# A change to a kernel

A Trainium2 kernel in Tile. Each change is traced through the code before it is run; then its result is given, and at the end why.

## The inputs

From the reference program:

~~~python
D_MODEL = 2048
BATCH = 1
SEQ = 256
DEPTH = 1
GRID_W = 64
GM_GROUPS = 8
GM_HEAD = 128
GM_WIDTH = GM_GROUPS * GM_HEAD
CHUNK = 128
NA_HEADS = 16
NA_HEAD_DIM = 64
NA_WIDTH = NA_HEADS * NA_HEAD_DIM
NA_KR = 8
NA_KC = 16
N_BRANCH = 2
IN_COLS = 2 * GM_WIDTH + 3 * NA_WIDTH + N_BRANCH * D_MODEL
D_FF = 5504
CONV_W = 3
RMS_EPS = 1e-6
LN_EPS = 1e-5
NEG_INF = -1e30
kernel_name = "hybrid_gmlp_natten_convffn_encoder"
_drawn_inputs = setup_inputs
def setup_inputs(seed: int = 0) -> dict:
    key = jax.random.key(seed)
    ks = jax.random.split(key, 17)
    f32 = jnp.float32
    n = lambda k, s: jax.random.normal(k, s, f32)
    return {
        "x": n(ks[0], (BATCH, SEQ, D_MODEL)),
        "norm_mix": 1.0 + 0.1 * n(ks[1], (DEPTH, D_MODEL)),
        "w_in": n(ks[2], (DEPTH, D_MODEL, IN_COLS)) * D_MODEL ** -0.5,
        "gm_ln_g": 1.0 + 0.1 * n(ks[3], (DEPTH, GM_WIDTH)),
        "gm_ln_b": 0.01 * n(ks[4], (DEPTH, GM_WIDTH)),
        "gm_w_s": n(ks[5], (DEPTH, GM_GROUPS, CHUNK, CHUNK)) * CHUNK ** -0.5,
        "gm_b_s": 1.0 + 0.1 * n(ks[6], (DEPTH, GM_GROUPS, CHUNK)),
        "na_rpb": 0.5 * n(ks[7], (DEPTH, NA_HEADS, 2 * NA_KR - 1, 2 * NA_KC - 1)),
        "w_branch": n(ks[8], (DEPTH, GM_WIDTH + NA_WIDTH, D_MODEL)) * GM_WIDTH ** -0.5,
        "w_out": n(ks[9], (DEPTH, D_MODEL, D_MODEL)) * D_MODEL ** -0.5,
        "norm_ffn": 1.0 + 0.1 * n(ks[10], (DEPTH, D_MODEL)),
        "w_up": n(ks[11], (DEPTH, D_MODEL, 2 * D_FF)) * D_MODEL ** -0.5,
        "conv_k": n(ks[12], (DEPTH, CONV_W, 2 * D_FF)) * CONV_W ** -0.5,
        "conv_b": 0.01 * n(ks[13], (DEPTH, 2 * D_FF)),
        "w_down": n(ks[14], (DEPTH, D_FF, D_MODEL)) * D_FF ** -0.5,
        "norm_final": 1.0 + 0.1 * n(ks[15], (D_MODEL,)),
    }
def setup_inputs(seed=0):
    import zlib
    import numpy as np
    out = dict(_drawn_inputs(seed))
    spreads = {}
    factors = {'gm_ln_b': 8.0, 'conv_b': 8.0}
    for name, (base, spread) in spreads.items():
        noise = np.random.default_rng([zlib.crc32(name.encode()), seed]).standard_normal(out[name].shape)
        drawn = base * np.exp(spread * noise) if base else spread * noise
        out[name] = __import__('jax').numpy.asarray(drawn.astype(out[name].dtype))
    for name, factor in factors.items():
        out[name] = (out[name] * factor).astype(out[name].dtype)
    return out
~~~

## The kernel

This version passes the check below. Parts that the changes do not touch are left out, as marked.

~~~python
from contextlib import ExitStack
import concourse.bass as bass
import concourse.tile as tile
from concourse import mybir
from concourse._compat import with_exitstack
from concourse.masks import make_identity
F32 = mybir.dt.float32
F32R = mybir.dt.float32r
AF = mybir.ActivationFunctionType
OP = mybir.AluOpType
AX = mybir.AxisListType
PSUM = bass.MemoryType.PSUM
T = 256
D = 2048
NT = T // 128
KD = D // 128
GMW = 1024
GMG = 8
HEADS = 16
NAW = 1024
DFF = 5504
NF = DFF // 128
IN_COLS = 2 * GMW + 3 * NAW + 2 * D
U0, V0, Q0, K0, VA0, GA0, GB0 = 0, 1024, 2048, 3072, 4096, 5120, 7168
RPB_R, RPB_C = 15, 31
NEG = -1e30
ROWS = T // 64
NBLK = 4
WIN = 32
WIN0 = (0, 8, 24, 32)
UNION = 40
HPG = 4
RUN = (ROWS - 1) * RPB_C + WIN
RMS_EPS = 1e-6
LN_EPS = 1e-5
LOAD_AHEAD = 7
SPLIT_AHEAD = 3
WAKE = (9, 8)
V_QUADS, V_ORDER = ((5, 6), (0, 1, 6, 7, 8, 9, 10, 11, 12, 13, 2, 3, 4, 5, 14, 15))
VA_QUADS, VA_ORDER = ((2, 4, 6), (6, 7, 0, 1, 2, 3, 10, 11, 4, 5, 14, 15, 12, 13, 8, 9))
X_TURN = ((0, 0), (3, 1), (1, 2), (4, 2), (5, 3), (2, 4), (6, 6), (7, 9))
SPLIT_TO = (3, 4, 4, 7, 8, 8, 11, 12, 12)
STATS_AT, NORM_AT, LN_AT, WS_AT, LATE_AT, ATTN_AT = (7, 15, 31, 31, 33, 2)
LOAD_WS, LOAD_LN, LOAD_LATE = (13, (21, 16, 17), 14)
GELU_AT = (21, 18)
X_SUMS = ((1, 3, 4), (2, 6, 9), (6, 18, 19))
GATE_PAIRS = (2, 4, 6)
GATE_QUADS = ((2, 4, 6), (1, 3, 5))
GATE_ORDER = (tuple(range(16)), (0, 1, 4, 5, 2, 3, 8, 9, 6, 7, 12, 13, 10, 11, 14, 15))
OUT_PAIRS = (3, 5)
OUT_QUADS = ((3, 5), (1, 3))
# ... lines 52 to 58 stand in the diff
    nc = tc.nc
    ctx.enter_context(tc.manual_schedule())
    def pool(name, side="left", bufs=1, space=None):
        kw = {} if space is None else {"space": space}
        st = ExitStack()
        p = st.enter_context(tc.tile_pool(name=name, bufs=bufs, side=side, reuse_waits="tile", **kw))
        return p, st
    def keep(name, side="left", bufs=1, space=None):
        p, st = pool(name, side, bufs, space)
        ctx.push(st)
        return p
    psum = keep("psum", bufs=8, space=PSUM)
    const = keep("const")
    wpool = keep("weights")
    tmp = keep("tmp")
    hpool = keep("hT")
    ypool, y_st = pool("yT", "right")
    junk = tmp.tile([128, 512], F32, name="junk")
    def bank():
        return psum.tile([128, 512], F32, name="bank")
    pieces = []
    def plan(src, row0, nk, blocks):
        first = len(pieces)
        for k in range(0, nk, 2):
            pieces.append((src, row0 + k * 128, min(2, nk - k), blocks, 128 * src.shape[-1]))
        return first
    def plan_wide(src, row0, order, c0):
        first = len(pieces)
        for k in order:
            pieces.append((src, row0 + k * 128, 2, (c0, 512, 1, 0), 512))
        return first
    raw, split_t = {}, {}
    whole, units = {}, {}
# ... lines 92 to 94 left out
    def load_to(n):
        while n_loaded[0] < min(n, len(pieces)):
# ... lines 97 to 101 left out
            src, r0, kn, (c0, cn, nb, cs), step = pieces[i]
            w = wpool.tile([128, 2, 512], F32, name="wraw", bufs=LOAD_AHEAD)
            ld = src.shape[-1]
            if i == 0:
                for k in range(kn):
                    nc.sync.dma_start(w[:, k, :cn], src[r0:r0 + 128, c0 + k * step:c0 + k * step + cn])
            elif nb == 1:
                nc.sync.dma_start(
                    w[:, :kn, :cn],
                    bass.AP(tensor=src.tensor, offset=src.offset + r0 * ld + c0,
                            ap=[[ld, 128], [step, kn], [1, cn]]))
            else:
                for b in range(nb):
                    nc.sync.dma_start(
                        w[:, :kn, b * cn:(b + 1) * cn],
                        bass.AP(tensor=src.tensor, offset=src.offset + r0 * ld + c0 + b * cs,
# ... lines 118 to 121 left out
    def split_to(n):
        while n_split[0] < min(n, len(pieces)):
            i = n_split[0]
            n_split[0] += 1
            src, r0, kn, (c0, cn, nb, cs), step = pieces[i]
            w = raw.pop(i)
# ... lines 128 to 146 left out
    def at(i, f):
        tasks.setdefault(i, []).append(f)
    cur = [0]
    def run_tasks(i):
        while tasks.get(i):
            tasks[i].pop(0)()
    def begin(i):
        cur[0] = i
# ... lines 155 to 164 left out
    def natural(src, row0, nk, c0, cn, acts, done):
        n0 = plan(src, row0, nk, (c0, cn, 1, 0))
        return ("nat", n0, nk, cn, acts, done)
    def stationary(src, row0, nk, c0, cn, nb, cs, acts, done):
        n0 = plan(src, row0, nk, (c0, cn, nb, cs))
        return ("ws", n0, nk, cn * nb, acts, done)
    def spread_products(g, ps, i, h, l):
        kind, n0, nk, m, acts, done = g
        k0 = 2 * (i - n0)
        def high(k):
            for b, p in enumerate(ps):
                nc.tensor.matmul(p, h[:, k - k0, b * 128:(b + 1) * 128], acts(k), start=k == 0, stop=k == nk - 1)
        def low(k):
            for b, p in enumerate(ps):
                nc.tensor.matmul(p[:, :T], l[:, k - k0, b * 128:(b + 1) * 128], acts(k)[:, 0, :],
# ... lines 180 to 185 left out
        if len(lows) == 4 or last:
            while lows:
                lows.pop(0)()
        if last:
            high(nk - 1)
    def products(g, ps, i, b, h, l):
        kind, n0, nk, m, acts, done = g
        k0 = 2 * (i - n0)
        for kk in range(min(2, nk - k0)):
            k = k0 + kk
            a = acts(k)
            st, sp = k == 0, k == nk - 1
            p = ps[b][:, :m]
            xh = a[:, 0, b * 128:(b + 1) * 128]
            xl = a[:, 1, b * 128:(b + 1) * 128]
            nc.tensor.matmul(p, xh, h[:, kk, :m], start=st, stop=False)
            nc.tensor.matmul(p, xl, h[:, kk, :m], start=False, stop=False)
            nc.tensor.matmul(p, xh, l[:, kk, :m], start=False, stop=sp)
    lows = []
    def run_group(g, by_block=0):
        kind, n0, nk, m, acts, done = g
        nblk = NT if kind == "nat" else m // 128
        n1 = n0 + (nk + 1) // 2
        ps = None
        for i in range(n0, n1 - by_block):
            begin(i)
            h, l = split_t.pop(i)
            if ps is None:
                ps = [bank() for _ in range(nblk)]
            if kind == "ws":
                spread_products(g, ps, i, h, l)
                continue
            for b in range(nblk):
                products(g, ps, i, b, h, l)
        if not by_block:
            done(ps, n1)
            return
        for b in range(nblk):
            for i in range(n1 - by_block, n1):
                if b == 0:
# ... lines 226 to 232 stand in the diff
            i = n0 + 2 * q
# ... lines 234 to 248 stand in the diff
        at(j, lambda: act_sums_split(box, room, name))
    def triple(p, x, h, l, st, sp):
        xh, xl = x
# ... lines 252 to 290 stand in the diff
        P = C = None
        def x_of(k, t):
            a = acts(k)
            return a[:, 0, t * 128:(t + 1) * 128], a[:, 1, t * 128:(t + 1) * 128]
        def plain(i, t, c):
            h, l = split_t[i]
            triple(C[t][c], x_of(order[i - n0], t), h[:, c], l[:, c], i == n0, i == n1 - 1)
        for i in range(n0, n1 - tail):
            begin(i)
            q, r = divmod(i - n0, 2)
            if C is None:
                c = [bank() for _ in range(4)]
                C = [c[:2], c[2:]]
            if q not in quads:
                for t, c in ((0, 0), (0, 1), (1, 0), (1, 1)) if i > 1 else ((0, 0), (1, 0), (0, 1), (1, 1)):
                    plain(i, t, c)
                split_t.pop(i)
                continue
            st, sp = q == quads[0], q == quads[-1]
            k, k1 = order[2 * q:2 * q + 2]
            if r == 0:
                if st:
                    P = [bank() for _ in range(4)]
                (h0, l0), (h1, l1) = split_t[i], split_t[i + 1]
                triple(P[0], x_of(k, 0), h0[:, 0], l0[:, 0], st, sp)
                triple(C[0][0], x_of(k1, 0), h1[:, 0], l1[:, 0], False, False)
                triple(C[0][1], boxes[q]["acts"]["s"][3], h1[:, 1], l1[:, 1], False, False)
                split_t.pop(i)
# ... lines 319 to 327 stand in the diff
        if not tail:
            done[1](C, n1)
            return
        for t in range(NT):
            for c in range(2):
                for i in range(n1 - tail, n1):
                    if t == 0 and c == 0:
                        begin(i)
                    plain(i, t, c)
                done[1](C, t, c)
    def finish_tasks():
        i = cur[0] + 1
        while any(tasks.values()):
            run_tasks(i)
            i += 1
    ident = const.tile([128, 128], F32)
    make_identity(nc, ident)
    xin, xin_st = pool("xin")
    xs = xin.tile([128, NT, D], F32)
    def load_x(c0, n):
        nc.sync.dma_start(xs[:, :, c0:c0 + n],
                          bass.AP(tensor=x.tensor, offset=x.offset + c0, ap=[[D, 128], [128 * D, NT], [1, n]]))
    def rows(src, off, n):
        return bass.AP(tensor=src.tensor, offset=src.offset + off, ap=[[128, n], [1, 128]])
    def vec_T(name, src, off, n, dst, queue=None):
        t = xin.tile([n, 128], F32, name=name)
        def load():
            (queue or nc.sync).dma_start(t, rows(src, off, n))
        def go():
            p = bank()
            nc.tensor.transpose(p[:, :n], t, ident[:n, :n])
            nc.vector.tensor_copy(dst, p[:, :n])
        return load, go
    gmix = const.tile([128, KD], F32)
    gffn = const.tile([128, KD], F32)
    ck = const.tile([128, 4, 2 * NF], F32)
# ... lines 364 to 366 left out
    def load_ws():
        nc.sync.dma_start(ws_raw, bass.AP(tensor=w_s.tensor, offset=w_s.offset,
# ... lines 369 to 379 left out
    late = [vec_T("gf_rows", norm_ffn, 0, KD, gffn)]
    for j in range(3):
        late.append(vec_T(f"ck_rows{j}", conv_k, j * 2 * DFF, 2 * NF, ck[:, j, :]))
    late.append(vec_T("cb_rows", conv_b, 0, 2 * NF, ck[:, 3, :]))
# ... lines 384 to 404 left out
    def split_pair(p, dsts, gs):
        for kk in range(2):
            nc.scalar.activation(dsts[kk][:, 0, :], p[:, kk * T:(kk + 1) * T], AF.Copy,
                                 scale=1.0 if gs is None else gs[:, kk:kk + 1])
        for kk in range(2):
            hi, lo, v = dsts[kk][:, 0, :].bitcast(F32), dsts[kk][:, 1, :], p[:, kk * T:(kk + 1) * T]
            if gs is None:
                nc.vector.tensor_sub(lo, v, hi)
            else:
                nc.vector.scalar_tensor_tensor(lo, v, gs[:, kk:kk + 1], hi, op0=OP.mult, op1=OP.subtract)
    def split_plain(p, dst):
        nc.scalar.activation(dst[:, 0, :], p, AF.Copy)
        nc.vector.tensor_sub(dst[:, 1, :], p, dst[:, 0, :].bitcast(F32))
    def new_pair(p, name):
        t = p.tile([128, 2, 2, T], F32R, name=name)
        pair_of[p, name] = t
        return [t[:, kk] for kk in range(2)]
    xT, pair_of = [], {}
    for c in range(KD // 2):
        xT += new_pair(hpool, f"h{c}")
    x_pairs = [pair_of[hpool, f"h{c}"] for c in range(KD // 2)]
    def x_chunk(c):
        p = bank()
        for kk in range(2):
            k = c * 2 + kk
            for t in range(NT):
                nc.tensor.transpose(p[:, kk * T + t * 128:kk * T + (t + 1) * 128],
                                    xs[:, t, k * 128:(k + 1) * 128], ident)
        split_pair(p, xT[2 * c:2 * c + 2], gmix[:, 2 * c:2 * c + 2])
    yT = []
    first_rooms = ("t13", "t24", "h13", "h24", "l13", "l24", "s0", "s1", "s2")
    def first_room(name, dt):
        return ypool.tile([128, 2, 512], dt, name=f"y{first_rooms.index('t13' if name == 'f' else name)}")
    def open_y():
        for k in range(KD // 2):
            yT.extend(new_pair(ypool, f"y{k}"))
        ypool.tile([128, Y_GAP // 4], F32, name="gap")
    groups = []
    st1 = {}
    gm_pool = {}
    def post_sums(P, x, spare):
# ... lines 446 to 459 stand in the diff
            gm_pool["v4"] = [[v[t][:, c * 512:(c + 1) * 512] for c in range(2)] for t in range(NT)]
            post_sums(P, gm_pool["v4"], junk)
        at(i + 1, go)
    def ev_v(ps, i):
        add_sums(ps, gm_pool["v4"])
        su = gm_pool["sum"] = const.tile([128, NT], F32, name="vsum")
        def gelu(t):
            v = gm_pool["v"][t]
            nc.scalar.activation(v, v, AF.Gelu_apprx_tanh, scale=st1["r"][:, t:t + 1], accum_out=su[:, t:t + 1])
        for t in range(NT):
            at(GELU_AT[t], lambda t=t: gelu(t))
        at(LN_AT, ln_stats)
    def ln_stats():
        i = cur[0]
        nm = const.tile([128, NT], F32, name="nmu")
        s2 = const.tile([128, NT], F32, name="vs2")
        s4 = const.tile([128, NT, 2], F32, name="vs4")
        nr = const.tile([128, NT], F32, name="nmr")
        su = gm_pool["sum"]
        nc.vector.tensor_scalar(nm, su, -1.0 / GMW, None, op0=OP.mult)
        box = {}
        def squares(t):
            for c in range(2):
                nc.scalar.activation(junk, gm_pool["v"][t][:, c * 512:(c + 1) * 512], AF.Square,
                                     bias=nm[:, t:t + 1], accum_out=s4[:, t, c:c + 1])
        def scale():
            nc.vector.tensor_add(s2, s4[:, :, 0], s4[:, :, 1])
            box["r"] = rstd("ln", s2, GMW, LN_EPS)
            nc.vector.tensor_mul(nr, nm, box["r"])
        def normal(t):
            v = gm_pool["v"][t]
            nc.scalar.activation(v, v, AF.Identity, scale=box["r"][:, t:t + 1], bias=nr[:, t:t + 1])
# ... lines 492 to 501 left out
    def ev_u(j):
        def done(ps, i):
# ... lines 504 to 506 left out
            us = combine(ps)
# ... lines 508 to 515 left out
        return done
    def combine(ps):
        outs = []
        bs = []
        for p in ps:
# ... lines 521 to 526 left out
    def mix(g):
# ... lines 528 to 535 left out
        split_plain(y, yT[g])
    at_pool = {}
    def ev_va_sums(P, i):
        def go():
            va = at_pool["va"] = [first_room(n, F32) for n in ("t13", "t24")]
            at_pool["va4"] = [[v[:, c] for c in range(2)] for v in va]
            post_sums(P, at_pool["va4"], junk)
        at(i + 1, go)
    def ev_va(ps, i):
        add_sums(ps, at_pool["va4"])
# ... lines 546 to 549 left out
        def windows(r):
            for b in range(NBLK):
                c0 = (r % 2) * 64 + WIN0[b]
                nc.gpsimd.dma_start(at_pool["v"][r * WIN:(r + 1) * WIN, b, :],
                                    va[r // 2][c0:c0 + WIN].rearrange("p a b -> p (a b)"))
# ... lines 555 to 562 left out
    def ev_qk(j):
        def done(ps, i):
            a = combine(ps)
            rows_of = (slice(0, 64), slice(64, 128))
            def spread(b):
# ... lines 568 to 573 left out
                for s in range(2):
                    own, oth = rows_of[s], rows_of[1 - s]
                    qs = A.tile([128, T], F32R, name=f"qs{s}")
                    ks = A.tile([128, T], F32R, name=f"ks{s}")
                    nc.scalar.activation(packed(qs[own]), in_blocks(q[own]), AF.Copy)
                    nc.scalar.activation(ks[own], k[own], AF.Copy)
                    nc.scalar.activation(ks[oth], k[own], AF.Copy)
                    nc.vector.tensor_sub(packed(qs[oth]), in_blocks(q[own]), packed(qs[own]).bitcast(F32))
                    nc.vector.tensor_sub(KL[s][own], k[own], ks[own].bitcast(F32))
# ... lines 583 to 588 left out
        return done
    def bias_start(i, g):
        A = at_pool["p"]
        runs = []
        def load(b, r):
# ... lines 594 to 596 left out
            nc.gpsimd.dma_start(
                runs[t][half * 64 + r:half * 64 + 64:ROWS, :, :RUN],
                bass.AP(tensor=rpb.tensor,
                        offset=rpb.offset + (g * HPG * RPB_R + ROWS + r) * RPB_C + WIN0[b] - 16 * b,
                        ap=[[1, 16], [RPB_R * RPB_C, HPG], [1, RUN]]))
        def keep_window(b):
            t, half = divmod(b, 2)
            own = slice(half * 64, (half + 1) * 64)
            bias = at_pool["bias", g][own, t]
            low = {0: 7, NBLK - 1: 23}.get(b, 15)
            high = {0: 22, NBLK - 1: 38}.get(b, 30)
# ... lines 608 to 610 left out
            def select(dst, src, n, side):
                sign, base, k0, k1 = side
                nc.gpsimd.affine_select(out=dst[:, :, k0:k1], in_=src[:, :, k0:k1] if src is dst else src,
                                        pattern=[[0, n], [4 * sign, k1 - k0]], compare_op=OP.is_ge, fill=NEG,
                                        base=base + 4 * sign * k0, channel_multiplier=sign)
            for h in range(HPG):
                run = runs[t][own, h]
                select(bias[:, h].rearrange("p (i k) -> p i k", k=WIN),
                       bass.AP(tensor=run.tensor, offset=run.offset, ap=[run.ap[0], [RPB_C, ROWS], [1, WIN]]),
# ... lines 620 to 631 left out
    def attend(hp, i):
        A = at_pool["p"]
        box = {}
        def scores():
            Q, K, KL = at_pool.pop(("qk", hp))
            pp = [bank() for _ in range(2)]
            for s in range(2):
                for t in range(NT):
                    o = pp[s][:, t * ROWS * UNION:(t + 1) * ROWS * UNION].rearrange("p (r c) -> p r c", r=ROWS)
                    c, k0 = slice(t * 128, (t + 1) * 128), WIN0[2 * t]
                    for n, k in enumerate((K[s], KL[s])):
# ... lines 643 to 646 left out
            for s in range(2):
                for half in range(2):
                    own = slice(half * 64, (half + 1) * 64)
                    v = pp[s][own, :NT * ROWS * UNION].rearrange("p (t r c) -> p t r c", t=NT, c=UNION)
                    nc.vector.scalar_tensor_tensor(
                        sc[own, s].rearrange("p t (r c) -> p t r c", c=WIN), v[:, :, :, half * 8:half * 8 + WIN], 0.125,
                        bias[own, :, (2 * hp + s) % HPG].rearrange("p t (r c) -> p t r c", c=WIN),
# ... lines 654 to 657 left out
            box.update(p=sc, mx=mx, sm=sm)
            if hp % 2 and hp < HEADS // 2 - 1:
                bias_start(cur[0] + 1, hp // 2 + 1)
        def soft():
            sc, mx, sm = box["p"], box["mx"], box["sm"]
# ... lines 663 to 667 left out
        def weigh():
            sc, sm = box["p"], box["sm"]
# ... lines 670 to 672 left out
        def turn():
            sc = box["p"]
# ... lines 675 to 681 left out
            box["pT"] = pT
        def apply():
            pT = box["pT"]
# ... lines 685 to 691 left out
            at_pool["done"] = at_pool.get("done", 0) + 1
# ... lines 693 to 698 left out
        at(i + 5, turn)
# ... lines 700 to 703 left out
    def ev_gate(br, j):
        def done(ps, i):
# ... lines 706 to 708 left out
            for t in range(NT):
                nc.scalar.activation(g[:, t, :], ps[t], AF.Sigmoid, scale=st1["r"][:, t:t + 1])
        return done
    def ev_gate_sums(br):
        def done(P, i):
            def go():
                gate_tile(br)
                mg["x", br] = [[mg["t", br][:, t, c * 512:(c + 1) * 512] for c in range(2)] for t in range(NT)]
                post_sums(P, mg["x", br], junk)
            at(i + 1, go)
        return done
    def ev_gate_wide(br):
        def done(ps, i):
            g = mg["t", br]
            add_sums(ps, mg["x", br])
# ... lines 724 to 729 left out
        return done
    def ev_branch(br, j):
        def done(ps, i):
            g = mg[br, j]
            for t in range(NT):
                nc.vector.tensor_mul(g[:, t, :], ps[t], g[:, t, :])
            if br == 1:
                for t in range(NT):
                    nc.vector.tensor_add(g[:, t, :], g[:, t, :], mg[0, j][:, t, :])
                at(i + 2, lambda: turn_m(j))
        return done
    def open_m(half):
        p, mg["m_st", half] = pool(f"mT{half}")
        for c in range(half * 4, half * 4 + 4):
            mg["mT"] += new_pair(p, f"m{c}")
            mg["pairs"].append(pair_of[p, f"m{c}"])
    mg["mT"], mg["pairs"] = [], []
    def turn_m(j):
        if j == 2:
            open_m(1)
        g = mg[1, j]
        for k2 in range(2):
            p = bank()
            for kk in range(2):
                c = k2 * 2 + kk
                for t in range(NT):
                    nc.tensor.transpose(p[:, kk * T + t * 128:kk * T + (t + 1) * 128],
                                        g[:, t, c * 128:(c + 1) * 128], ident)
            k = j * 4 + k2 * 2
            split_pair(p, mg["mT"][k:k + 2], None)
    rs = {}
    def ev_sums(j, room):
        def done(P, i):
            x2 = rs["x2"]
            p1, p5, p6, p7 = P
            x11, x12, x21, x22 = (x2[:, t, c * 512:(c + 1) * 512] for t in range(2) for c in (j, j + 1))
            m = {}
            def first_half():
                ab, cd = room("t13", F32), room("t24", F32)
# ... lines 769 to 782 stand in the diff
    def load_residual(j):
        nc.gpsimd.dma_start(rs["x2"][:, :, j * 512:(j + 1) * 512],
                            bass.AP(tensor=x.tensor, offset=x.offset + j * 512,
                                    ap=[[D, 128], [128 * D, NT], [1, 512]]))
    def ev_out(g):
        def done(ps, i):
            x2 = rs["x2"]
            for t in range(NT):
                for c in range(2):
                    v = x2[:, t, (2 * g + c) * 512:(2 * g + c + 1) * 512]
                    nc.vector.tensor_add(v, ps[t][c], v)
            def squares(j):
                for t in range(NT):
                    nc.scalar.activation(junk, x2[:, t, j * 512:(j + 1) * 512], AF.Square,
                                         accum_out=rs["ss"][:, t, j:j + 1])
            for c in range(2):
                at(i + TURN_X2[g] + c, lambda j=2 * g + c: turn_x2(j))
                at(i + 3 + c, lambda j=2 * g + c: squares(j))
            if g == 1:
                at(i + 5, norm2)
        return done
    def norm2():
        s = const.tile([128, NT], F32, name="ss2")
        nc.vector.tensor_reduce(s, rs["ss"], axis=AX.X, op=OP.add)
        r = rstd("n2", s, D, RMS_EPS)
        at(cur[0] + 3, lambda: rs.__setitem__("rb", bcast_cols(r)))
    def turn_x2(j):
        x2 = rs["x2"]
        for k2 in range(2):
            p = bank()
            for kk in range(2):
                c = j * 4 + k2 * 2 + kk
                for t in range(NT):
                    nc.tensor.transpose(p[:, kk * T + t * 128:kk * T + (t + 1) * 128],
                                        x2[:, t, c * 128:(c + 1) * 128], ident)
            k = j * 4 + k2 * 2
            rs["h", k], rs["h", k + 1] = new_pair(hpool, f"h{k // 2}")
            split_pair(p, (rs["h", k], rs["h", k + 1]), gffn[:, k:k + 2])
    ff = {}
    def ev_up(f0, nb):
# ... lines 823 to 828 stand in the diff
                u = tmp.tile([128, T], F32, name="ta", bufs=6)
                nc.vector.tensor_add(u, p[:, :T], t)
                a.append(u)
            def conv(b):
                c = []
                for u, ch in ((a[b], f0 + b), (a[n + b], NF + f0 + b)):
                    nc.vector.tensor_mul(u, u, rs["rb"])
                    v = ff["p"].tile([128, T], F32, name="tc", bufs=4)
                    nc.scalar.activation(v, u, AF.Identity, scale=ck[:, 1, ch:ch + 1], bias=ck[:, 3, ch:ch + 1])
                    c.append((u, v, ch))
                for u, v, ch in c:
                    nc.vector.scalar_tensor_tensor(v[:, 1:], u[:, :T - 1], ck[:, 0, ch:ch + 1], v[:, 1:],
                                                   op0=OP.mult, op1=OP.add)
                    nc.vector.scalar_tensor_tensor(v[:, :T - 1], u[:, 1:], ck[:, 2, ch:ch + 1], v[:, :T - 1],
                                                   op0=OP.mult, op1=OP.add)
                at(cur[0] + 1, lambda: gate(b, c[0][1], c[1][1]))
            def gate(b, g, v):
# ... lines 846 to 851 stand in the diff
        return done
    fin = {}
    def add_down(p, t, j):
        x2 = rs["x2"]
        c = slice(j * 512, (j + 1) * 512)
        nc.vector.tensor_add(x2[:, t, c], p, x2[:, t, c])
    def square_columns(t, j):
        nc.scalar.activation(junk, rs["x2"][:, t, j * 512:(j + 1) * 512], AF.Square,
                             accum_out=fin["ss"][:, t, j:j + 1])
    def scale_columns(t, j):
        c = rs["x2"][:, t, j * 512:(j + 1) * 512]
        nc.vector.tensor_mul(c, c, fin["g", j])
    def ev_down(ps, i):
        for j in range(2):
            for t in range(NT):
                add_down(ps[t][j], t, j)
        def squares(j):
            for t in range(NT):
                square_columns(t, j)
        def columns(j):
            for t in range(NT):
                scale_columns(t, j)
            fin["load"]()
        for j in range(2):
            at(i + 2 + j, lambda j=j: squares(j))
            at(i + 4 + j, lambda j=j: columns(j))
    def finish_start():
        fin["part"] = const.tile([128, NT], F32, name="part")
        nc.vector.tensor_reduce(fin["part"], fin["ss"][:, :, 0:2], axis=AX.X, op=OP.add)
        nc.vector.tensor_scalar(fin["part"], fin["part"], 1.0 / D, RMS_EPS, op0=OP.mult, op1=OP.add)
    def finish(ps, t, c):
        x2 = rs["x2"]
        add_down(ps[t][c], t, 2 + c)
# ... lines 885 to 913 left out
                (nc.scalar if n == 3 else nc.sync).dma_start(out[0, t * 128:(t + 1) * 128, cuts[n]:cuts[n + 1]],
                                                             x2[:, t, cuts[n]:cuts[n + 1]])
        if t:
            write()
        else:
            fin["out"] = write
    w_in2 = w_in[0]
    w_br, w_o, w_u, w_d = w_branch[0], w_out[0], w_up[0], w_down[0]
    xt = lambda k: xT[k]
    s_room = {}
    def sums_room(name, dt):
        return s_room["p"].tile([128, 2, 512], dt, name=name)
    def odd_room(name, dt):
        return s_room["odd"].tile([128, 2, 512], dt, name=name)
    first_sums = {2 * q: {} for q, _, _ in X_SUMS}
    g_v = wide(w_in2, 0, V_ORDER, V0, xt, V_QUADS, first_room, (ev_v_sums, ev_v), first_sums,
               odd_room)
    g_va = wide(w_in2, 0, VA_ORDER, VA0, xt, VA_QUADS, first_room, (ev_va_sums, ev_va), first_sums)
    for n, (q, i, j) in enumerate(X_SUMS):
        sum_acts_at(i, j, first_sums[2 * q], lambda q=q: x_pairs[q],
                    lambda name, dt, i=i: first_room("s2" if name == "f" and i < 9 else name, dt), f"s{n}")
    g_u = [stationary(w_in2, 0, KD, U0 + j * 512, 512, 1, 0, xt, ev_u(j)) for j in range(2)]
    def g_qk(j):
        return stationary(w_in2, 0, KD, Q0 + j * 256, 256, 2, K0 - Q0, xt, ev_qk(j))
    def g_gate(br, j):
        return natural(w_in2, 0, KD, (GA0, GB0)[br] + j * 512, 512, xt, ev_gate(br, j))
    def g_branch(br, j):
        return natural(w_br, br * 1024, 8, j * 512, 512, lambda k: yT[br * 8 + k], ev_branch(br, j))
    g_at = [g_qk(0), g_gate(0, 0), g_qk(1), g_gate(1, 0), g_qk(2), g_gate(0, 1), g_qk(3), g_gate(1, 1),
            g_branch(0, 0), g_branch(0, 1)]
    g_m = [g_branch(1, 0), g_branch(1, 1)]
    x_sums, m_sums = ({2 * q: {} for q in qs} for qs in (GATE_PAIRS, OUT_PAIRS))
    g_gw = [wide(w_in2, 0, GATE_ORDER[br], (GA0, GB0)[br] + 1024, xt, GATE_QUADS[br], sums_room,
# ... lines 947 to 953 stand in the diff
    for n, q in enumerate(OUT_PAIRS):
        i = g_o[0][1] + 3 + 3 * n
        sum_acts_at(i, i + 1, m_sums[2 * q], lambda q=q: mg["pairs"][q], sums_room, f"s{n}")
    g_up = []
# ... lines 958 to 968 stand in the diff
    at(0, lambda: x_chunk(0))
    at(0, lambda: first["rest"]())
    at(0, lambda: keep_awake(WAKE[1]))
    for c, i in X_TURN[1:]:
        at(i, lambda c=c: x_chunk(c))
    xsq = const.tile([128, NT, 4], F32)
    def x_stats(c, t):
        nc.scalar.activation(junk, xs[:, t, c * 512:(c + 1) * 512], AF.Square, accum_out=xsq[:, t, c:c + 1])
    def x_norm():
        s = const.tile([128, NT], F32, name="ss1")
        nc.vector.tensor_reduce(s, xsq, axis=AX.X, op=OP.add)
        r = rstd("n1", s, D, RMS_EPS)
        st1["r"] = r
    for n in range(8):
        at(STATS_AT + n, lambda n=n: x_stats(*divmod(n, 2)))
    at(NORM_AT, x_norm)
    at(LATE_AT, lambda: st1.__setitem__("rb", bcast_cols(st1["r"])))
    G, G_st = pool("gmlp", "right")
    gm_pool["p"] = G
    gm_pool["wsT"] = G.tile([128, GMG, 128], F32, name="wsT")
    gm_pool["g"] = G.tile([128, GMW], F32, name="lng")
    gm_pool["b"] = G.tile([128, GMW], F32, name="lnb")
    gm_pool["bs"] = G.tile([128, GMG, 128], F32, name="bsb")
    preload[LOAD_WS] = [load_ws]
    for n, (dst, src) in enumerate(((gm_pool["g"], ln_g), (gm_pool["b"], ln_b),
                                    (gm_pool["bs"].rearrange("p a b -> p (a b)"), b_s))):
        preload[LOAD_LN[n]] = [lambda dst=dst, src=src: nc.sync.dma_start(
            dst, bass.AP(tensor=src.tensor, offset=src.offset, ap=[[0, 128], [1, GMW]]))]
    def turn_ws(h):
        p = bank()
        for g in range(4):
            nc.tensor.transpose(p[:, g * 128:(g + 1) * 128], ws_raw[:, h * 4 + g, :], ident)
# ... lines 1001 to 1003 left out
    preload[LOAD_LATE] = [ld for ld, _ in late]
    for n, (_, f) in enumerate(late):
        at(LATE_AT + n // 2, f)
    def open_attn():
        xin_st.close()
        A, at_pool["st"] = pool("attn")
# ... lines 1010 to 1016 left out
    s_room["odd"], odd_st = pool("odd")
# ... lines 1018 to 1023 left out
    G_st.close()
    mg["p"], mg_st = pool("merge", "right")
    for g in g_at[1:]:
        run_group(g)
    run_group(g_m[0])
    assert at_pool["done"] == HEADS // 2
    at_pool["st"].close()
    open_m(0)
    s_room["p"], s_st = pool("sums")
    for g in g_m[1:]:
        run_group(g)
    for g in g_gw:
        run_wide(g)
    s_st.close()
    for g in g_m2:
        run_group(g)
    rs["ss"] = const.tile([128, NT, 4], F32, name="ss_2")
    def open_x2():
        mg_st.close()
        y_st.close()
        xp, xp_st = pool("x2", "right")
        ctx.push(xp_st)
        rs["x2"] = xp.tile([128, NT, D], F32, name="x2")
        s_room["p"], s_room["st"] = pool("sums")
        for j in range(4):
            load_residual(j)
    at(g_o[0][1] + 2, open_x2)
    for g in g_o:
        run_wide(g)
    s_room["st"].close()
    for half in (1, 0):
        mg["m_st", half].close()
    fa, fa_st = pool("act")
# ... lines 1057 to 1062 stand in the diff
    at(g_up[0][1] + 3, open_conv)
    for g in g_up:
        run_group(g)
    def open_fin():
        fc["st"].close()
        fin["p"], fin_st = pool("fin", "right")
        ctx.push(fin_st)
        for _ in range(2):
            load_fin()
    fin["ss"] = const.tile([128, NT, 4], F32, name="ss_3")
    at(g_dn[0][1] + 6, open_fin)
    def load_fin():
        j = fin["next"] = fin.get("next", -1) + 1
        fin["g", j] = fin["p"].tile([128, 512], F32, name="gfin", bufs=2)
        nc.gpsimd.dma_start(fin["g", j], bass.AP(tensor=norm_final.tensor, offset=norm_final.offset + j * 512,
                                                 ap=[[0, 128], [1, 512]]))
    fin["load"] = load_fin
    at(g_dn[1][1] + 20, sqrt_ready)
    at(g_dn[1][1] + 24, finish_start)
    run_wide(g_dn[0])
    run_wide(g_dn[1], SPLIT_AHEAD + 1)
    finish_tasks()
_INS = ['x', 'norm_mix', 'w_in', 'gm_ln_g', 'gm_ln_b', 'gm_w_s', 'gm_b_s', 'na_rpb', 'w_branch', 'w_out',
        'norm_ffn', 'w_up', 'conv_k', 'conv_b', 'w_down', 'norm_final']
_OUTS = [((1, 256, 2048), 'float32')]
def kernel(**inputs):
    import numpy as _np
    import concourse.bacc as _bacc
    import concourse.tile as _tile
    from concourse import mybir as _mybir
    from concourse.bass_utils import run_bass_kernel_spmd as _run
    nc = _bacc.Bacc("TRN2", target_bir_lowering=False, num_devices=1, dynamic_dma_scratch_size=4096)
    arrays, args = {}, []
# ... lines 1096 to 1099 left out
    for i, (shape, dtype) in enumerate(_OUTS):
# ... lines 1101 to 1105 left out
    got = tuple(r.results[0][f"out_{i}_dram"] for i in range(len(_OUTS)))
    return got[0]
~~~

## The check

Each version is built for the chip and then run in the instruction-level simulator with its race detector on. The run must end, and the outputs must be finite and agree with the reference within bounds. A version can fail by a data race, a semaphore race, a deadlock, NaN or inf, wrong values, a read of memory that it has not written, or a refusal by the build. The simulator fills memory that was never written with NaN and refuses most reads of bytes that still belong to an earlier tile. Tile gives a tile its slot at its first write; tiles of one tag take their slots in the order in which the code first writes them, while other ready work may be reordered; a deadlock over slots is found when the kernel is built. The race detector takes semaphore waits and drains, with what follows from them, as order. Queue order serves between TensorE's matmuls and transposes, except in the row-tile case below; on another engine it does not order a compute instruction's write after an earlier compute instruction's read, whatever the distance. It also counts as data races, when nothing orders them, two engines on one PSUM bank and 32-partition quadrant, reads included; two matmuls from different row tiles of one tiling mode into one bank and quadrant; and two Pool instructions in which different Q7 cores both read or both write the same 16 partitions, the cores being counted from each operand's start partition. A wait on an engine's compute instruction covers its earlier compute instructions. Most reads of SBUF or PSUM bytes last written under another tensor's name are refused, padding included.

## Change 1, to the kernel above

~~~diff
--- before.py
+++ after.py
@@ -52,7 +52,8 @@
 OUT_ORDER = (tuple(range(16)), (0, 1, 6, 7, 2, 3, 10, 11, 4, 5, 8, 9, 12, 13, 14, 15))
 TURN_X2 = (13, 1)
 Y_GAP = 224
-DOWN_QUADS = ((2, 4, 6, 8, 10, 12, 14, 16, 18), (3, 5, 7, 9, 11, 13, 15, 17))
+DOWN_PAIRS = (3, 5, 7, 8, 10, 12, 13, 15, 16, 18, 19)
+DOWN_QUADS = (DOWN_PAIRS, (1, 3, 5, 7, 8, 10, 12, 13, 15, 17, 18))
 @with_exitstack
 def trunk_kernel(ctx, tc, x, norm_mix, w_in, ln_g, ln_b, w_s, b_s, rpb, w_branch, w_out,
                  norm_ffn, w_up, conv_k, conv_b, w_down, norm_final, out):
@@ -226,7 +227,7 @@
                     begin(i)
                 products(g, ps, i, b, *split_t[i])
             done(ps, b)
-    def wide(src, row0, order, c0, acts, quads, room, done, sums=None, odd=None, lead=5):
+    def wide(src, row0, order, c0, acts, quads, room, done, sums=None, odd=None, stored=None):
         n0 = plan_wide(src, row0, order, c0)
         boxes = {}
         for n, q in enumerate(quads):
@@ -234,15 +235,16 @@
             own = odd if odd and n % 2 else room
             whole[i] = whole[i + 1] = None
             units[i], units[i + 1] = 1, 2
+            late = q - 1 in quads
             b = boxes[q] = {}
-            if sums is None:
+            if stored:
                 b["acts"] = {}
-                sum_acts_at(i - 5, i - 4, b["acts"], lambda k=order[2 * q]: ff["ap"][k // 2], room, "s")
+                at(i - 4, lambda b=b, k=order[2 * q]: stored(k // 2, b["acts"]))
             else:
                 b["acts"] = sums[order[2 * q]]
-            at(i - lead, lambda i=i, b=b: weight_sums(i, b, room))
-            at(i - 2, lambda b=b, own=own: weight_sums_split(b, own, 0))
-            at(i - 1, lambda b=b, own=own: weight_sums_split(b, own, 1))
+            at(i - 1 if late else i - 3, lambda i=i, b=b: weight_sums(i, b, room))
+            for h in range(2):
+                at(i - 1 + h if late else i - 2, lambda b=b, own=own, h=h: weight_sums_split(b, own, h))
         return ("wide", n0, order, acts, quads, boxes, done)
     def sum_acts_at(i, j, box, pair, room, name):
         at(i, lambda: act_sums(pair(), box, room))
@@ -252,39 +254,40 @@
         nc.tensor.matmul(p, xh, h, start=st, stop=False)
         nc.tensor.matmul(p, xl, h, start=False, stop=False)
         nc.tensor.matmul(p, xh, l, start=False, stop=sp)
+    def act_blocks(w, a11, a21, a12, a22):
+        s3, n1, p2, s4 = (w[:, n * 128:(n + 1) * 128] for n in range(4))
+        nc.vector.tensor_sub(s3, a11, a21)
+        nc.vector.tensor_sub(n1, a22, a21)
+        nc.vector.tensor_add(p2, n1, a11)
+        nc.vector.tensor_sub(s4, a12, p2)
     def act_sums(a, box, room):
         w = room("f", F32)
         f = w[:, 0].rearrange("p (k t) -> p k t", k=2)
         nc.vector.tensor_add(f, a[:, :, 0, :].bitcast(F32), a[:, :, 1, :].bitcast(F32))
-        s1, s2, s3, s4 = (w[:, 1, n * 128:(n + 1) * 128] for n in range(4))
-        nc.vector.tensor_add(s1, f[:, 0, 128:], f[:, 1, 128:])
-        nc.vector.tensor_sub(s3, f[:, 0, :128], f[:, 0, 128:])
-        nc.vector.tensor_sub(s2, s1, f[:, 0, :128])
-        nc.vector.tensor_sub(s4, f[:, 1, :128], s2)
+        act_blocks(w[:, 1], *(f[:, k, t * 128:(t + 1) * 128] for k in range(2) for t in range(2)))
         box["w"] = w
     def act_sums_split(box, room, name):
         w = box.pop("w")
         o = room(name, F32R)
         nc.scalar.activation(o[:, 0], w[:, 1], AF.Copy)
         nc.vector.tensor_sub(o[:, 1], w[:, 1], o[:, 0].bitcast(F32))
-        box["s"] = [(o[:, 0, n * 128:(n + 1) * 128], o[:, 1, n * 128:(n + 1) * 128]) for n in range(4)]
+        box["s"] = sums_of(o)
+    def sums_of(o):
+        return [(o[:, 0, n * 128:(n + 1) * 128], o[:, 1, n * 128:(n + 1) * 128]) for n in range(4)]
     def weight_sums(i, box, room):
         r0, r1 = whole.pop(i), whole.pop(i + 1)
         t13, t24 = room("t13", F32), room("t24", F32)
-        nc.gpsimd.tensor_sub(t13[:, 0], r0[:, 1], r0[:, 0])
-        nc.gpsimd.tensor_sub(t13[:, 1], r1[:, 1], r0[:, 1])
-        nc.gpsimd.tensor_sub(t24[:, 0], r1[:, 1], t13[:, 0])
-        nc.gpsimd.tensor_sub(t24[:, 1], r1[:, 0], t24[:, 0])
+        nc.vector.tensor_add(t13[:, 0], r0[:, 0], r0[:, 1])
+        nc.vector.tensor_add(t24[:, 1], t13[:, 0], r1[:, 1])
+        nc.vector.tensor_add(t13[:, 1], r0[:, 1], r1[:, 1])
+        nc.vector.tensor_add(t24[:, 0], r1[:, 0], t24[:, 1])
         box["w"] = (t13, t24)
-        box["t"] = {}
     def weight_sums_split(box, room, n):
-        t = box["w"][n]
-        name = ("13", "24")[n]
+        t, name = box["w"][n], ("13", "24")[n]
         h, l = room("h" + name, F32R), room("l" + name, F32R)
         nc.scalar.activation(h, t, AF.Copy)
         nc.vector.tensor_sub(l, t, h.bitcast(F32))
-        box["t"][1 + n] = (h[:, 0], l[:, 0])
-        box["t"][3 + n] = (h[:, 1], l[:, 1])
+        box.setdefault("t", {}).update({m: (h[:, c], l[:, c]) for c, m in enumerate(((1, 3), (4, 2))[n])})
     def run_wide(g, tail=0):
         kind, n0, order, acts, quads, boxes, done = g
         n1 = n0 + len(order)
@@ -319,9 +322,9 @@
                 split_t.pop(i + 1)
                 continue
             S, W = boxes[q]["acts"]["s"], boxes[q]["t"]
-            triple(P[1], S[0], *W[1], st, sp)
-            triple(P[3], S[2], *W[3], st, sp)
-            triple(P[2], S[1], *W[2], st, sp)
+            triple(P[1], S[1], *W[1], st, sp)
+            triple(P[3], S[0], *W[3], st, sp)
+            triple(P[2], S[2], *W[2], st, sp)
             triple(C[1][0], x_of(k1, 1), *W[4], False, False)
             if sp:
                 done[0](P, i)
@@ -446,14 +449,14 @@
         p1, p5, p6, p7 = P
         (x11, x12), (x21, x22) = x
         nc.scalar.activation(x11, p1, AF.Copy)
-        nc.vector.tensor_add(spare, p6, x11)
+        nc.vector.tensor_sub(spare, x11, p6)
         nc.vector.tensor_add(x12, p5, spare)
         nc.vector.tensor_add(x21, p7, spare)
         nc.vector.tensor_add(x22, p5, x21)
     def add_sums(ps, x):
         for t in range(NT):
             for c in range(2):
-                nc.vector.tensor_add(x[t][c], ps[t][c], x[t][c])
+                (nc.vector.tensor_sub if c else nc.vector.tensor_add)(x[t][c], ps[t][c], x[t][c])
     def ev_v_sums(P, i):
         def go():
             v = gm_pool["v"] = [gm_pool["p"].tile([128, GMW], F32, name=f"vg{t}") for t in range(NT)]
@@ -769,14 +772,14 @@
                 m["v"], m["u3"], m["w"] = cd[:, 0], cd[:, 1], ab[:, 0]
                 nc.scalar.activation(ab[:, 0], p1, AF.Copy)
                 nc.vector.tensor_add(x11, p1, x11)
-                nc.vector.tensor_add(ab[:, 1], p6, ab[:, 0])
+                nc.vector.tensor_sub(ab[:, 1], ab[:, 0], p6)
                 nc.vector.tensor_add(m["v"], p5, ab[:, 1])
                 nc.vector.tensor_add(m["u3"], p7, ab[:, 1])
                 nc.vector.tensor_add(m["w"], p5, m["u3"])
             def second_half():
-                nc.vector.tensor_add(x12, x12, m["v"])
+                nc.vector.tensor_sub(x12, x12, m["v"])
                 nc.vector.tensor_add(x21, x21, m["u3"])
-                nc.vector.tensor_add(x22, x22, m["w"])
+                nc.vector.tensor_sub(x22, x22, m["w"])
             at(i + 1, first_half)
             at(i + 2, second_half)
         return done
@@ -823,6 +826,7 @@
         def done(ps, i):
             n = nb
             a = []
+            own = {}
             for p in ps:
                 t = tmp.tile([128, T], F32, name="tb", bufs=3)
                 nc.scalar.activation(t, p[:, T:], AF.Copy)
@@ -846,6 +850,17 @@
                 nc.scalar.activation(g, g, AF.Silu)
                 nc.vector.tensor_mul(g, g, v)
                 at(cur[0] + 1, lambda: split_plain(g, ff["a"][f0 + b]))
+                own[b] = g
+                if b and f0 // 2 in ff["kept"]:
+                    at(cur[0] + 2, sums)
+                    at(cur[0] + 3, sums_split)
+            def sums():
+                own["w"] = ff["more"].tile([128, 512], F32, name="sw")
+                act_blocks(own["w"], *(own[k][:, t * 128:(t + 1) * 128] for k in range(2) for t in range(2)))
+            def sums_split():
+                o = ff["more"].tile([128, 2, 512], F32R, name="so")
+                split_plain(own["w"], o)
+                nc.gpsimd.dma_start(ff["kept"][f0 // 2], o.bitcast(F32))
             at(i + 1, lambda: conv(0))
             if n > 1:
                 at(i + (5 if f0 + 3 == NF else 3), lambda: conv(1))
@@ -947,7 +962,7 @@
                  (ev_gate_sums(br), ev_gate_wide(br)), x_sums) for br in range(2)]
     g_m2 = [g_branch(br, j) for j in (2, 3) for br in range(2)]
     g_o = [wide(w_o, 0, OUT_ORDER[g], g * 1024, lambda k: mg["mT"][k], OUT_QUADS[g], sums_room,
-                (ev_sums(2 * g, sums_room), ev_out(g)), m_sums, lead=5 if g else 3) for g in range(2)]
+                (ev_sums(2 * g, sums_room), ev_out(g)), m_sums) for g in range(2)]
     for n, q in enumerate(GATE_PAIRS):
         i = g_gw[0][1] - 3 + 3 * n
         sum_acts_at(i, i + 1, x_sums[2 * q], lambda q=q: x_pairs[q], sums_room, f"s{n}")
@@ -958,11 +973,23 @@
     for f in range(0, NF, 2):
         nb = min(2, NF - f)
         g_up.append(stationary(w_u, 0, KD, f * 128, nb * 128, 2, DFF, lambda k: rs["h", k], ev_up(f, nb)))
-    h_room = {n: f"h{i}" for i, n in enumerate(("t13", "t24", "h13", "h24", "l13", "l24", "f", "s"))}
+    h_room = {n: f"h{i}" for i, n in enumerate(("t13", "t24", "h13", "h24", "l13", "l24", "s0", "s1"))}
     def down_room(name, dt):
         return hpool.tile([128, 2, 512], dt, name=h_room[name])
-    g_dn = [wide(w_d, 0, range(NF), g * 1024, lambda k: ff["a"][k], DOWN_QUADS[g], down_room,
-                 (ev_sums(2 * g, down_room), ev_down if g == 0 else finish)) for g in range(2)]
+    def stored(pair, box):
+        n = ff["turn"] = ff.get("turn", -1) + 1
+        o = down_room(f"s{n % 2}", F32R)
+        nc.gpsimd.dma_start(o.bitcast(F32), ff["kept"][pair])
+        box["s"] = sums_of(o)
+    def down_order(g):
+        free = [p for p in range(NF // 2) if p not in DOWN_PAIRS]
+        kept = list(DOWN_PAIRS)
+        pairs = [(kept if q in DOWN_QUADS[g] else free).pop(0) for q in range(NF // 2)]
+        return tuple(2 * p + kk for p in pairs for kk in range(2)) + (NF - 1,)
+    g_dn = [wide(w_d, 0, down_order(g), g * 1024, lambda k: ff["a"][k], DOWN_QUADS[g], down_room,
+                 (ev_sums(2 * g, down_room), ev_down if g == 0 else finish), stored=stored) for g in range(2)]
+    dram = keep("dram", space=bass.MemoryType.DRAM)
+    ff["kept"] = {p: dram.tile([128, 2, 512], F32, name=f"sums{p}") for p in DOWN_PAIRS}
     preload[0] = [lambda: load_x(0, 256)]
     for n, (c, _) in enumerate(X_TURN[1:]):
         preload[n + 2] = [lambda c=c: load_x(256 * c, 256)]
@@ -1057,6 +1084,8 @@
     ctx.push(fa_st)
     ff["ap"] = [fa.tile([128, min(2, NF - k), 2, T], F32R, name=f"a{k // 2}") for k in range(0, NF, 2)]
     ff["a"] = [ff["ap"][k // 2][:, k % 2] for k in range(NF)]
+    ff["more"], more_st = pool("more")
+    ctx.push(more_st)
     fc = {}
     def open_conv():
         ff["p"], fc["st"] = pool("conv", "right")
~~~

### Trace

1. Hunks in order.
 - Constants: `DOWN_PAIRS` is new and `DOWN_QUADS` goes from 9 and 8 quads to 11 and 11.
 - `wide`: `lead` goes, `stored` comes; weight sums move from i-5 to i-3, or i-1 when `late`; splits move to i-2, or i-1 and i.
 - `act_blocks`, `act_sums`, `weight_sums`, splits: new formulas. Weight sums move from Pool to Vector; tags t13, t24, h13, h24, l13, l24.
 - `run_wide`: the pairing of S and W changes.
 - `post_sums`, `add_sums`, `ev_sums`: signs.
 - `ev_up`: computes sums of kept pairs, tiles `sw` and `so`, and stores them to DRAM.
 - `g_o`: `lead` dropped.
 - Down: `h_room` names, `stored`, `down_order`, a DRAM pool.
 - A `more` pool after `act`.

2. Algebra. With a11, a21, a12, a22 passed as (k,t) = (0,0), (0,1), (1,0), (1,1), `act_blocks` gives S0 = a11-a21, S1 = a22-a21, S2 = a11+a22-a21, S3 = a12-S2. `weight_sums` gives t13 = (b11+b12, b12+b22), t24[1] = b11+b12+b22 = T, t24[0] = b21+T. The map `((1, 3), (4, 2))[n]` makes W1 = b11+b12, W3 = b12+b22, W4 = b21+T, W2 = T.
 Products: p1 = a11·b11, p5 = S1·W1, p7 = S0·W3, p6 = S2·T. C01 receives S3·b22, C10 receives a22·W4, C00 receives a12·b21.

3. Do the signs recover the product? `spare` = p1-p6.
 - c12 = C01-(p5+p1-p6) = (a12-S2)b22 + S2·T - S1(b11+b12) - a11·b11. Since S2-S1 = a11, this is a12·b22 + a11·b12. Right.
 - c21 = a22(b21+T) + p7 + p1 - S2·T = a22·b21 + (a11-a21)(b12+b22-T) + a11·b11 = a22·b21 + a21·b11. Right.
 - c22 = -(p5+p7+p1-p6) = S2·b22 + a11·b12 - (a11-a21)(b12+b22) = a22·b22 + a21·b12. Right.
 `add_sums` computes ps-x for c = 1, which is this sign. In `ev_sums` the residual takes `tensor_sub(x12, x12, m["v"])` and `tensor_sub(x22, x22, m["w"])`, then `ev_out` or `add_down` adds ps: consistent. Each new `tensor_sub` reads one PSUM operand, which the Trainium skill's PSUM page allows on VectorE (at most one PSUM tensor input).

4. Order of chunks. `down_order(0)`: positions equal `DOWN_PAIRS`, so the order is 0..42. `down_order(1)`: positions 1, 3, 5, 7, 8, 10, 12, 13, 15, 17, 18 take pairs 3, 5, 7, 8, 10, 12, 13, 15, 16, 18, 19; the other ten positions take the ten free pairs; 42 is last. Every chunk appears once, and `order[2 * q] // 2` is always a key of `ff["kept"]`. The tail of four covers indices 39 to 42; the last quad uses 36 and 37, with `ev_sums` at 38 and 39, before `finish` is called.

5. Late quads. For 7 and 8, i is 14 and 16. Quad 8 sums at 15 and splits h13 at 15 in `begin(15)`, before the code issues quad 7's `triple(P[1], S[1], *W[1], st, sp)` at 15. Does a one-slot tag break or cycle here? The new tile must wait for the old tile's readers; those are TensorE instructions at 15, needing W made at 12 (i-2 for quad 7) and S loaded at 10 (i-4); `split_t[15]` was already taken at 14 by `split_t[i + 1]`. Nothing they need sits behind the blocked ScalarE copy. The old code wrote the single `s` tag at i-4, which was the previous quad's own index, ahead of that quad's reads, with the same wait shape. No cycle is found. The h24 split falls at 16, after quad 7's reads at 15 and before W is read at 17.

6. t13 and t24 reuse: quad 7 splits at 12, quad 8 sums at 15; quad 10 (i = 20) sums at 17, after quad 8's splits at 15 and 16. At the end of group 0, quad 19 (i = 38) splits at 37 and 38, `ev_sums` takes both tags at 40 and 41, and group 1's quad 1 (i = 45) sums at 42. Ordered. Raw pieces: late sums read pieces i and i+1 at i-1. With a seven-deep `wraw`, a load waits for a free slot, and the last read of a piece is a Vector read issued soon. The fill of `whole` is in lines left out; the old i-5 already required i+1 six ahead, and now at most four ahead is needed.

7. First phase. V quads 5 and 6: i = 10 and 12, sums at 7 and 11, splits at 8, 8 and 11, 12, with quad 6 in `odd_room`. VA quad 2: i = 20, sums at 17, both splits at 18. `X_SUMS` then takes `f`, sharing t13's tag, at 18; `wide` registers its tasks first, so the splits precede it. Quad 4 sums at 21, after f's read at 19. Gate group 1 quad 1 sums at its n0-1, and the pool is open. Out group 0 sums at n0+3, after `open_x2` at n0+2; group 1 at n0'-1, after `second_half` at n0'-3. Closed.

8. Stored sums. Who writes them? `gate` for b = 1 runs at i+4, `sums` at i+6, `sums_split` at i+7. `own[0]` is a `tc` tile of four; conv(0) and conv(1) take all four, and the next group's conv(0) comes at i+9, so both are still held. The pair with delayed conv is f0 = 40, pair 20, not kept; f0 = 42 has n = 1. The product is fully written before `sums`, and `so` holds hi and lo blocks in the layout `sums_of` reads. Each of the 11 DRAM tiles is written whole before a read; pair 19 is stored well before group 0 begins, since two up groups follow it. Tile tracks the DRAM tile's access, so the load waits for completion.

9. `s0`/`s1` alternate: q3 at 2, q5 at 6, q7 at 10, q8 at 12 (tag of q5, read at 10 and 11), q10 at 16 (q7 read at 14, 15), q12 at 20, q13 at 22 (q10 read 20, 21), q15 at 26, q16 at 28, q18 at 32, q19 at 34, then group 1 at 41 on s1 (q18 read 36, 37). Every load follows the earlier reads. The h tags were last read by the final up group, which ends at n0.

10. Operands. The DMAs run on GpSimd between SBUF and DRAM with `bitcast(F32)` both ways, so no cast. The stored bits were already rounded into `so`, so the matmul sees legal float32r values; whether the builder objects to a float32r operand filled through an F32 view is not printed. The shapes are all [128,2,512], 4 KiB per partition, equal to the h tag's 2·2·256 words.

11. PSUM: P and C take four banks each of eight. Group 1's C takes group 0's P banks, read at 40; its P at index 45 waits for `ev_down`, issued at group 0's end. No cycle. Space: `more` adds 2 KiB plus 4 KiB; split-tile counts are left out, so no total can be formed. The DRAM pool outlives `xin`, but it is another memory space.

12. Weighing. The algebra is exact, each reuse is ordered, and no read precedes its writer. The riskiest access is the early h13 write in late quads, closed by step 5: the readers it waits for depend on nothing behind it. Residual risk lies in the unprinted space total and a float32r check on DMA-filled operands. The forecast is a pass.

Verdict before the run: it passes the check (chance of passing: 77 in 100).

### Result

The version passed the check.

## Why change 1 passed

A near version deadlocked:

~~~text
DeadlockException: Deadlock detected!
Tile h0_12089 (needed by I-12091, InstActivation from kernel.py::773) is waiting for a slot of tag 'h0' (without tag= or offset=, a tile's tag is its name) of pool 'hT' (bufs=1); all of that tag's slots are held by h0_12083.
Tile gfin_12229 (needed by I-12230, InstDMACopy from kernel.py::1106) is waiting for a slot of tag 'gfin' (without tag= or offset=, a tile's tag is its name) of pool 'fin' (bufs=2); all of that tag's slots are held by gfin_11300, gfin_11302.
[cut]
~~~

From that version to this one:

~~~diff
--- before.py
+++ after.py
@@ -53,5 +53,5 @@
 TURN_X2 = (13, 1)
 Y_GAP = 224
-DOWN_PAIRS = (3, 5, 7, 9, 11, 12, 14, 16, 17, 19, 20)
+DOWN_PAIRS = (3, 5, 7, 8, 10, 12, 13, 15, 16, 18, 19)
 DOWN_QUADS = (DOWN_PAIRS, (1, 3, 5, 7, 8, 10, 12, 13, 15, 17, 18))
 @with_exitstack
~~~

The deciding reuse is tag `h0`, the slot of `t13` in `down_room`, where the two down groups meet. Group 0's last quad is 19 (indices 38 and 39). `done[0](P, i)` at 39 puts `first_half` at 40 and `second_half` at 41. Group 1's quad 1 (i = 45) sums its weights at `i - 3` = 42, after both. `DOWN_PAIRS`, ending in 19, keeps this right.

In the near version it ends in 20, so `first_half` falls at 42 and `second_half` at 43. The task for quad 1's `weight_sums` was registered while `wide` ran, so it stands ahead of `first_half` in the list for 42 and takes the slot, the holder that the message calls `h0_12083`. `first_half` then needs `room("t13", F32)`; its ScalarE `nc.scalar.activation(ab[:, 0], p1, AF.Copy)` is line 773 by the diff's line numbers, where the message puts I-12091. The slot is freed only after `weight_sums_split` at 43, whose ScalarE copy stands behind that blocked activation. The kernel enters `tc.manual_schedule()`, which keeps each engine's instructions in the order written, so the wait closes on itself.

The `gfin` wait is likely a consequence: the third `load_fin` needs `scale_columns`, which stands behind on VectorE.

The deciding rule, from the message: a one-slot tag's next tile waits until the holder is released.

The trace in hindsight. The forecast was right. Step 6 decided it: `first_half` and `second_half` at 40 and 41, group 1's quad 1 sums at 42, the order that the near version breaks. Step 12 named the early h13 write as the riskiest access; that place holds, but the near version failed at the `t13` tag instead. One sentence of step 3 is false: not each new `tensor_sub` reads a PSUM operand, since those in `act_blocks` and `second_half` read SBUF alone. The limit of one PSUM input is still kept, so the forecast does not change.

Step 6 also leaned on the left-out filling of `whole`. Step 8 took Tile's ordering of the DRAM tiles as given, step 10 left the float32r view open, and step 11 left the space total open. The pass settles these for the build and the simulator; a chip run is not run.

To carry over. When the list of fused steps in one group is moved or lengthened, compare the index of its closing tasks with the first early task of the next group on the same one-slot tag, and at equal indices use the order of registration.
